# A change to a kernel

A Trainium2 kernel in raw Bass. Each change is traced through the code before it is run; then its result is given, and at the end why.

## The inputs

From the reference program:

~~~python
D_MODEL = 1024
BATCH = 1
SEQ = 128
DEPTH = 2
DEC_BATCH = 1
DEC_SEQ = 256
PAST_LEN = 128
GRID_W = 64
N_EVEN = (DEPTH + 1) // 2
N_ODD = DEPTH // 2
CONV_DIM = 512
CONV_K = 3
POOL_WINDOWS = (2, 4, 8, 16)
N_POOL = 4
POOL_DIM = 512
POOL_GROUP = POOL_DIM // N_POOL
EVEN_IN = 3 * CONV_DIM + POOL_DIM
EVEN_MIX = CONV_DIM + POOL_DIM
N_HEADS = 8
QK_NOPE = 128
QK_ROPE = 64
QK_HEAD = QK_NOPE + QK_ROPE
V_DIM = 128
Q_RANK = 384
KV_RANK = 256
ROPE_THETA = 10000.0
Q_BLOCK = 128
FNET_GROUPS = 4
FNET_GROUP_DIM = 64
FNET_DIM = FNET_GROUPS * FNET_GROUP_DIM
ODD_IN = Q_RANK + KV_RANK + QK_ROPE + FNET_DIM
ODD_MIX = N_HEADS * V_DIM + FNET_DIM
D_FF = 2816
N_EXPERTS = 8
TOP_K = 2
D_FF_EXPERT = 1792
ALPHA = (2 * DEPTH) ** 0.25
BETA = (8 * DEPTH) ** -0.25
LN_EPS = 1e-5
RMS_EPS = 1e-6
kernel_name = "hybrid_diffusion_prefix_trunk_step"
~~~

The reference program's inputs, by name, type and shape:

~~~text
x_prompt: float32 [1, 128, 1024]
x_sample: float32 [1, 256, 1024]
cache_ckv: float32 [1, 1, 128, 256]
cache_kpe: float32 [1, 1, 128, 64]
c: float32 [1, 1024]
c_ctx: float32 [1024]
ada_w: float32 [2, 1024, 6144]
ada_b: float32 [2, 6144]
ln_g: float32 [2, 2, 1024]
ln_b: float32 [2, 2, 1024]
ev_w_in: float32 [1, 1024, 2048]
ev_conv_w: float32 [1, 3, 512]
ev_pool_w: float32 [1, 4, 128, 128]
ev_pool_scale: float32 [1, 512]
ev_w_out: float32 [1, 1024, 1024]
ffn_w_gate: float32 [1, 1024, 2816]
ffn_w_up: float32 [1, 1024, 2816]
ffn_w_down: float32 [1, 2816, 1024]
od_w_in: float32 [1, 1024, 960]
od_q_norm: float32 [1, 384]
od_kv_norm: float32 [1, 256]
od_w_q_b: float32 [1, 384, 1536]
od_w_kv_b: float32 [1, 256, 2048]
od_fnet_w: float32 [1, 256, 256]
od_w_out: float32 [1, 1280, 1024]
moe_router: float32 [1, 1024, 8]
moe_w_gate: float32 [1, 8, 1024, 1792]
moe_w_up: float32 [1, 8, 1024, 1792]
moe_w_down: float32 [1, 8, 1792, 1024]
~~~

## The kernel

This version passes the check below. Parts that the changes do not touch are left out, as marked.

~~~python
from contextlib import ExitStack
import numpy as np
import concourse.bass as bass
from concourse import mybir
F32 = mybir.dt.float32
F32R = mybir.dt.float32r
I32 = mybir.dt.int32
ALU = mybir.AluOpType
ACT = mybir.ActivationFunctionType
AX = mybir.AxisListType
P = 128
D = 1024
KD = D // P
SEQ, DEC, PAST = 128, 256, 128
TOK = SEQ + DEC
NG = TOK // P
DEPTH = 2
# ... lines 18 to 25 left out
FG, FGD = 4, 64
# ... lines 27 to 31 left out
ALPHA = float((2 * DEPTH) ** 0.25)
LN_EPS, RMS_EPS = 1e-5, 1e-6
SCALE = float((NOPE + ROPE) ** -0.5)
SLOT = 6144
PANEL = SLOT // KD
NPANEL = 6 * D // PANEL
UCOL = 256
# ... lines 39 to 42 left out
TABLE = 16
def columns(parts):
    at, out = 0, {}
# ... lines 46 to 91 left out
        at = 0
# ... lines 93 to 103 left out
        n, at = self.n, self.n % RING
# ... lines 105 to 114 left out
        before = self.used[slot]
# ... lines 116 to 125 left out
def plan():
# ... lines 127 to 136 left out
    for p, s in zip(range(4, 8), (1, 2, 3, 1)):
        r.unit(("ada", NPANEL + p), s, 1)
# ... lines 139 to 141 left out
    r.unit(("odout", 1), 2, 1)
    pair = (list(r.landed), list(r.used))
# ... lines 144 to 149 stand in the diff
def build(nc, x_prompt, x_sample, cache_ckv, cache_kpe, c, c_ctx, ada_w, ada_b, ln_g, ln_b, ev_w_in, ev_conv_w,
          ev_pool_w, ev_pool_scale, ev_w_out, ffn_w_gate, ffn_w_up, ffn_w_down, od_w_in, od_q_norm, od_kv_norm,
# ... lines 152 to 154 left out
    with ctx:
        def sb(name, shape, dt=F32):
# ... lines 157 to 163 stand in the diff
        WS = nc.alloc_sbuf_tensor_at("sb_split_weights", [P, RING, 2, PIECE], F32R, offset=ring_at + 4 * SLOT)
        AS = nc.alloc_sbuf_tensor_at("sb_split_acts", [P, SLOT], F32R, offset=ring_at + 12 * SLOT)
        X = sb("x", [P, NG, D])
        HT = sb("ht", [P, KD, TOK])
        GB = sb("gate_rows", [P, 2, D])
        LG = sb("ln_gain", [P, D])
        LB = sb("ln_bias", [P, D])
# ... lines 171 to 181 stand in the diff
        scratch_at = nc.sbuf_base - 4 * SCRATCH
        PS = ctx.enter_context(nc.psum_tensor("ps", [P, 8, 512], F32))
        def cst(name, rows=P):
            at, n = BASE[name]
            return CST[0:rows, at:at + n]
        ident = cst("ident")
# ... lines 188 to 210 left out
        U, KDUP, QHT, CKT, FNW, GT = (r4(a, n) for a, n in ((U, NG), (KDUP, 4), (QHT, 3), (CKT, 2), (FNW, 2), (GT, 2)))
# ... lines 212 to 218 left out
        (HK, YACC, PM, PG, PT, ESIL, EH, YSB, POSA, GA, ROUT, MS) = carve(
            NG * D, NG * D, TOK, TOK, TOK, UCOL, UCOL, D, CODES * NG, CODES * NG, KD * NE, 900)
        HK, YACC, PM, PG, PT = (r4(a, n) for a, n in ((HK, NG), (YACC, NG), (PM, NG), (PG, NG), (PT, NG)))
        XES = AS[:, 0:2 * D].rearrange("p (s n) -> p s n", s=2)
# ... lines 223 to 248 stand in the diff
        pieces = Pieces()
        FF_FIRST = [pieces.take(2) for _ in range(4)] + [pieces.take(1)]
# ... lines 251 to 265 left out
        ADA_GROUPS = (range(0, NPANEL), range(NPANEL, NPANEL + 4), range(NPANEL + 4, 2 * NPANEL))
# ... lines 267 to 275 left out
        def more_items(eng):
            eng.wait_ge(tab_ready, 1)
# ... lines 278 to 281 left out
        def _(sp):
            def free(name):
                sl, _, before = ring.units[name]
                if before:
                    sp.wait_ge(used[sl], before)
# ... lines 287 to 289 left out
            def load(name, src):
                free(name)
                rows, n = src.shape
                panel(slot(name), src, n, rows // P, name)
            def raw_free(n, more=0):
                if isinstance(n, int) and n < RING:
                    return
                sp.wait_ge(lo_done, n - (RING - 1) + more)
            def gate_up_piece(piece, gate, up, more=0):
# ... lines 299 to 301 left out
                sp.dma_start(dst[:, :, 0:UCOL], gate).then_inc(raw_in[at], 16)
                sp.dma_start(dst[:, :, UCOL:2 * UCOL], up).then_inc(raw_in[at], 16)
            def down_piece(piece, down, free=False):
# ... lines 305 to 307 left out
                sp.dma_start(RAW[:, at, :], down).then_inc(raw_in[at], 16)
# ... lines 309 to 311 left out
            def ff_gate_up(piece, u, c):
                cols = bass.ds(u * UCOL, UCOL)
# ... lines 314 to 316 left out
            def moe_gate_up(piece, e, u, c, more=0):
                one, rows, cols = bass.ds(e, 1), slice(2 * c * P, (2 * c + 2) * P), slice(u * UCOL, (u + 1) * UCOL)
# ... lines 319 to 331 left out
            def ada(n):
# ... lines 333 to 339 stand in the diff
                    sp.dma_start(X[:, 0, :], x_prompt[0]).then_inc(x_in, 16)
                    sp.dma_start(X[:, 1:NG, :], x_sample[0].rearrange("(g p) d -> p g d", p=P)).then_inc(x_in, 16)
# ... lines 342 to 345 left out
            for n in ADA_GROUPS[1]:
                ada(n)
            sp.wait_ge(used[0], ring_before_ff[0])
# ... lines 349 to 358 left out
            sp.wait_ge(y_ps, 2 * NG)
# ... lines 360 to 369 left out
            with sp.Fori(0, NH // 2) as i:
                sp.wait_ge(used[3], i + pair_base[1][3])
# ... lines 372 to 377 left out
                for k in range(2):
                    sp.dma_start(WR[:, 3, 1152 + 256 * k:1408 + 256 * k].rearrange("p (h c) -> p h c", h=2),
                                 kvb[:, k, two, 0:NOPE]).then_inc(landed[3], 16)
                    sp.dma_start(WR[:, 3, 1664 + 256 * k:1920 + 256 * k].rearrange("p (h c) -> p h c", h=2),
                                 kvb[:, k, two, NOPE:NOPE + VD]).then_inc(landed[3], 16)
            moe_item(0, 0, 1)
            more = more_items(sp)
            with sp.Fori(0, more) as j:
                e = sp.value_load(TAB[0:1, bass.ds(j + 2 + TABLE, 1)], min_val=0, max_val=NE - 1)
# ... lines 387 to 393 stand in the diff
            sp.wait_ge(kv_out, 32)
# ... lines 395 to 428 stand in the diff
            pool.wait_ge(u_dve, 4)
            for g, win in enumerate(WINDOWS):
                pool.wait_ge(u_act, 8 + g + 1)
                src, width, step, bufs = UP[:, g, :], UW, 1, (SA, SBB)
                while step < win:
                    width -= step
                    dst = bufs[0]
                    ch(pool.tensor_tensor(dst[:, 0:width], src[:, 0:width], src[:, step:step + width], ALU.add))
                    src, bufs, step = dst, (bufs[1], bufs[0]), step * 2
                for tok, at, n in SEGU:
                    lo = at - win // 2
                    ch(pool.tensor_tensor(PP[:, g, tok:tok + n], src[:, lo:lo + n], ICNT[:, g, tok:tok + n], ALU.mult))
                for tok, at, n in SEGU:
                    last = pool.tensor_tensor(PP[:, g, tok:tok + n], PP[:, g, tok:tok + n], UP[:, g, at:at + n], ALU.subtract)
# ... lines 443 to 450 stand in the diff
            pool.dma_start(KVN, od_kv_norm[0].partition_broadcast(P)).then_inc(kvn_in, 16)
            pool.dma_start(FNW, od_fnet_w[0].rearrange("(k p) n -> p k n", p=P)).then_inc(fnw_in, 16)
# ... lines 453 to 463 stand in the diff
                if p == 0:
                    pool.wait_ge(odu, 2 * NG)
                last = pool.tensor_copy(KDUP[:, g if g == 0 else g + 1, b * ROPE:(b + 1) * ROPE],
                                        U[:, g, QR + KVR:QR + KVR + ROPE])
            last.then_inc(kd_ready, 1)
# ... lines 469 to 478 stand in the diff
            act.dma_start(ROWS[27:35, :], latent_cond).then_inc(rows_in, 16)
# ... lines 480 to 491 stand in the diff
                for q in (0, 1, 2, 3, 5):
                    g, half = divmod(q, 2)
                    cond = min(g, 1)
                    act.wait_ge(xt_t, 2 * NG * st + q + 1)
                    for b in range(4):
                        k = half * 4 + b
                        last = nc.scalar.activation(HT[:, k, g * P:(g + 1) * P], PS[:, q, b * P:(b + 1) * P], ACT.Identity,
                                                    scale=MT[:, l, (3 * j + 1) * KD + k, cond:cond + 1],
                                                    bias=MT[:, l, 3 * j * KD + k, cond:cond + 1])
# ... lines 501 to 511 left out
                    last.then_inc(u_act, 1)
            for g in range(NPOOL):
# ... lines 514 to 520 stand in the diff
                act.wait_ge(raw_in[at], land)
                if used_up is not None:
                    act.wait_ge(w_used, used_up)
                nc.scalar.copy(WS[:, at, 0, :], RAW[:, at, :]).then_inc(hi_done, 1)
            def ff_hidden(f, b):
                act.wait_ge(g_ps, f + 1)
                nc.scalar.activation(SIL, PS[:, 6, 0:TOK], ACT.Silu).then_inc(sil, 1)
                act.wait_ge(ff_h, f + 1)
                nc.scalar.copy(HFS[:, b, 0, :], HF).then_inc(fh_hi, 1)
            act.wait_ge(ht_d, 2)
            act.wait_ge(ht_a, 10)
            for k in range(KD):
                if k == 0:
                    act.wait_ge(mm_b, NPANEL + 4)
                nc.scalar.copy(HX[:, 0, k, :], HT[:, k, :]).then_inc(hx_hi, 1)
# ... lines 536 to 539 left out
            with act.Fori(0, FF_ITERS) as i:
                for b in range(2):
                    for c in range(RING):
                        high(ff_piece(i * 2 + b, c), ff_used(i * 2 + b, c))
# ... lines 544 to 550 stand in the diff
                act.wait_ge(odi_ps, q + 1)
                nc.scalar.copy(U[:, g, h * 480:(h + 1) * 480], PS[:, q, 0:480]).then_inc(odu, 1)
            act.wait_ge(odu, 2 * NG)
            for g in range(NG):
                for b, (lo, n) in enumerate(((0, QR), (QR, KVR))):
                    last = nc.scalar.activation(T[:, b * 512:b * 512 + n], U[:, g, lo:lo + n], ACT.Square,
                                                accum_out=SM[:, 40 + 3 * b + g:41 + 3 * b + g])
                    act_last = last
                    if (g, b) != (NG - 1, 1):
# ... lines 560 to 566 stand in the diff
                    ins = nc.scalar.activation(QHT[:, q, :], PS[:, q, 0:TOK], ACT.Identity, scale=COLS[:, 16 + q:17 + q])
                elif q < 5:
# ... lines 569 to 571 left out
                ins.then_inc(odt_a, 1)
            act.wait_ge(o_ready, 1)
            with act.Fori(0, NH // 2) as i:
# ... lines 575 to 577 left out
                for cc in range(NC6 + 2):
                    if cc < NC6:
                        n = P * (keys(COMBOS[cc][1])[1] - keys(COMBOS[cc][1])[0])
                        act.wait_ge(nmax, i * NC6 + cc + 1)
                        nc.scalar.activation(PB[:, cc % 2, 0:n], PS[:, cc % 2, 0:n], ACT.Exp, scale=SCALE,
                                             bias=SM[:, 104 + cc % 2:105 + cc % 2],
                                             accum_out=SM[:, 106 + cc % 2:107 + cc % 2]).then_inc(e_done, 1)
                    if cc >= 2:
                        b = cc - 2
# ... lines 587 to 593 stand in the diff
                act.wait_ge(hkt_ps, q + 1)
                nc.scalar.copy(HK[:, g, half * 512:(half + 1) * 512], PS[:, 1 + q, :]).then_inc(hk, 1)
            act.wait_ge(d_ready, 1)
            nc.scalar.activation(MS[:, 3:6], MS[:, 0:3], ACT.Exp).then_inc(ex_ready, 1)
            def dispatched(i):
                act.wait_ge(disp_ps, i + 1)
                nc.scalar.copy(XES[:, 0, :], PS[:, 4:6, :].rearrange("p a n -> p (a n)")).then_inc(xe_hi, 1)
            def y_out(i):
                act.wait_ge(yd, i)
                nc.scalar.copy(YSB, PS[:, 2:4, :].rearrange("p a n -> p (a n)")).then_inc(ysb, 1)
            def item(i, first):
                for u in range(UNITS_E):
                    v = i * UNITS_E + u
                    act.wait_ge(gu_ps, v + 1)
                    nc.scalar.activation(ESIL, PS[:, 0, 0:UCOL], ACT.Silu).then_inc(esil, 1)
# ... lines 609 to 614 left out
                    act.wait_ge(t_ps, v + 1)
                    nc.scalar.copy(EHS[:, 0, :], PS[:, 1, 0:UCOL]).then_inc(eht_hi, 1)
# ... lines 617 to 622 left out
            dispatched(0)
            item(0, True)
# ... lines 625 to 631 stand in the diff
            V = nc.vector
            for ct in range(4):
                V.memset(Z[:, ct, :], 0.0)
# ... lines 635 to 667 stand in the diff
                dve.wait_ge(sd_ready, n)
                ch(V.reciprocal(r, r))
                ch(V.tensor_tensor(w, v, r, ALU.mult))
                ch(V.tensor_tensor(w, w, r, ALU.mult))
                ch(V.tensor_scalar(w, w, -0.5, 1.5, ALU.mult, ALU.add))
# ... lines 673 to 693 stand in the diff
                    return PS[:, 2 * g:2 * g + 2, :].rearrange("p a n -> p (a n)")
                return y
            def modulate(st):
                l, j = divmod(st, 2)
                dve.wait_ge(mt_ready, l + 1)
                dve.wait_ge(xt_t, 2 * NG * st + 5)
# ... lines 700 to 727 left out
            def low(piece):
                n, at, _ = piece
                dve.wait_ge(hi_done, n + 1)
                V.tensor_tensor(WS[:, at, 1, :], RAW[:, at, :], WS[:, at, 0, :].bitcast(F32), ALU.subtract)\
                    .then_inc(lo_done, 1)
            def ff_hidden(f, b):
                dve.wait_ge(sil, f + 1)
                dve.wait_ge(up_ps, f + 1)
                if not (isinstance(f, int) and f == 0):
                    dve.wait_ge(fh_lo, f)
                V.tensor_tensor(HF, SIL, PS[:, 7, 0:TOK], ALU.mult).then_inc(ff_h, 1)
                dve.wait_ge(fh_hi, f + 1)
                V.tensor_tensor(HFS[:, b, 1, :], HF, HFS[:, b, 0, :].bitcast(F32), ALU.subtract).then_inc(fh_lo, 1)
            for k in range(KD):
                dve.wait_ge(hx_hi, k + 1)
                V.tensor_tensor(HX[:, 1, k, :], HT[:, k, :], HX[:, 0, k, :].bitcast(F32), ALU.subtract).then_inc(hx_lo, 1)
# ... lines 744 to 747 left out
            with dve.Fori(0, FF_ITERS) as i:
                for b in range(2):
                    for c in range(RING):
                        low(ff_piece(i * 2 + b, c))
# ... lines 752 to 758 stand in the diff
            f0 = QR + KVR + ROPE
            dve.wait_ge(ssq, 1)
            for g in range(NG):
                for b in range(FG):
                    at = 6 * (g * FG + b)
                    ch(V.bn_stats(T[:, at:at + 6], U[:, g, f0 + b * FGD:f0 + (b + 1) * FGD]))
                    ch(V.bn_aggr(T[:, 100 + at:102 + at], T[:, at:at + 6]))
# ... lines 766 to 773 stand in the diff
            dve.wait_ge(kvn_in, 16)
            for g in range(NG):
                last = V.scalar_tensor_tensor(U[:, g, QR:QR + KVR], U[:, g, QR:QR + KVR], SM[:, 85 + g:86 + g], KVN,
                                              ALU.mult, ALU.mult)
            last.then_inc(odn, 1)
            for g in range(NG):
                for b in range(FG):
                    j = g * FG + b
                    part = U[:, g, f0 + b * FGD:f0 + (b + 1) * FGD]
                    last = V.tensor_scalar(part, part, T[:, 100 + 6 * j:101 + 6 * j], SM[:, 88 + j:89 + j],
                                           ALU.subtract, ALU.mult)
            last.then_inc(odn, 1)
            def rope(x, ps, signal):
                ch(V.tensor_tensor(T[:, 512:768], x, odc("cos"), ALU.mult))
                ch(V.tensor_tensor(T[:, 768:1024], ps, odc("sin"), ALU.mult))
                V.tensor_tensor(x, T[:, 512:768], T[:, 768:1024], ALU.add).then_inc(signal, 1)
            dve.wait_ge(oddc_in, 32)
            dve.wait_ge(odt_a, 6)
            dve.wait_ge(rot_ps, 1)
            rope(KPT[:, 2 * P:4 * P], PS[:, 6, 0:DEC], kpt_ready)
            for q in range(4):
                j, seg = divmod(q, 2)
                dve.wait_ge(f1_ps, q + 1)
                dst = FA[:, j, 0:256] if seg == 0 else FA[:, j, 256:768]
                V.tensor_copy(dst, PS[:, q, 0:256 if seg == 0 else 512]).then_inc(fa, 1)
            for j in range(2):
                dve.wait_ge(f2_ps, j + 1)
                V.tensor_copy(FT[:, j, :], PS[:, 4 + j, 0:TOK]).then_inc(ft, 1)
# ... lines 802 to 806 left out
            with dve.Fori(0, NH // 2) as i:
# ... lines 808 to 815 left out
                for cc in range(NC6 + 3):
                    if cc < NC6:
# ... lines 818 to 821 left out
                        V.tensor_scalar(nm, mx, -SCALE, None, ALU.mult).then_inc(nmax, 1)
                    if 1 <= cc <= NC6:
# ... lines 824 to 827 left out
                        ch(V.reciprocal(SM[:, 110 + b % 2:111 + b % 2], den))
                        V.tensor_scalar(PB[:, b % 2, 0:n], PB[:, b % 2, 0:n], SM[:, 110 + b % 2:111 + b % 2], None,
                                        ALU.mult).then_inc(p_ready, 1)
                    if cc >= 3:
                        b = cc - 3
                        h, qt = COMBOS[b]
                        dve.wait_ge(o_ps, i * NC6 + b + 1)
# ... lines 835 to 841 stand in the diff
            take = lambda: MS[:, next(cut) + 4:][:, 0:24].rearrange("p (g e) -> p g e", g=NG)
            L, EQ, VI, K1, K2, L2, G, G2, M, PMX = (take() for _ in range(10))
# ... lines 844 to 846 left out
            dve.wait_ge(lg_ps, 1)
# ... lines 848 to 857 left out
            V.tensor_tensor(M, K1, K2, ALU.add).then_inc(m_ready, 1)
            V.tensor_tensor(MS[:, 0:3], m2, m1, ALU.subtract).then_inc(d_ready, 1)
            V.memset(YACC.rearrange("p a n -> p (a n)"), 0.0).then_inc(cb_done, 1)
            dve.wait_ge(ex_ready, 1)
# ... lines 862 to 867 left out
            dve.wait_ge(m_ready, 1)
            dve.wait_ge(pos_ps, 1)
# ... lines 870 to 875 left out
            last.then_inc(pos_ready, 1)
            row = lambda at, n: MS[0:1, at:at + n]
            EX, PF, IX, CB, TF = row(320, 16), row(336, 16), row(352, 16), row(370, 256), row(640, 33)
# ... lines 879 to 888 left out
            for b, name in enumerate(("cand_code", "cand_expert")):
                part = TF[:, 1 + TABLE * b:1 + TABLE * (b + 1)]
# ... lines 891 to 895 left out
            V.tensor_copy(TAB[:, :], TF).then_inc(tab_ready, 1)
            dve.wait_ge(pos_ready, 1)
# ... lines 898 to 907 left out
            def turned(i):
                dve.wait_ge(ptt_ps, i)
                V.tensor_copy(PT.rearrange("p a n -> p (a n)"), PS[:, 6, 0:TOK]).then_inc(pt_sb, 1)
            def combined(j, q):
                g, half = divmod(q, 2)
                y = YACC[:, g, half * 512:(half + 1) * 512]
                dve.wait_ge(cb_ps, j * 2 * NG + q + 1)
                V.tensor_tensor(y, PS[:, 6 + q % 2, :], y, ALU.add).then_inc(cb_done, 1)
            def dispatched(i):
                dve.wait_ge(xe_hi, i + 1)
                V.tensor_tensor(XES[:, 1, :], PS[:, 4:6, :].rearrange("p a n -> p (a n)"), XES[:, 0, :].bitcast(F32),
                                ALU.subtract).then_inc(xe_done, 1)
            def item(i, first, j=0):
                dve.wait_ge(disp_ps, i + 1)
# ... lines 922 to 924 left out
                for u in range(UNITS_E):
                    v = i * UNITS_E + u
                    dve.wait_ge(esil, v + 1)
                    V.tensor_tensor(EH, ESIL, PS[:, 0, UCOL:2 * UCOL], ALU.mult).then_inc(eh, 1)
# ... lines 929 to 934 left out
                    dve.wait_ge(eht_hi, v + 1)
                    V.tensor_tensor(EHS[:, 1, :], PS[:, 1, 0:UCOL], EHS[:, 0, :].bitcast(F32), ALU.subtract)\
                        .then_inc(eht_lo, 1)
                    for c in range(2, RING):
                        low(e_piece(v, c))
                    if u in (1, 2, 3) and not first:
                        if u == 1:
                            dve.wait_ge(cb_done, j * 2 * NG + 1)
# ... lines 943 to 951 left out
            one_hot(PG, more, True, pg_ready)
            turned(more + 1)
            dve.wait_ge(cb_done, more * 2 * NG + 1)
# ... lines 955 to 967 stand in the diff
                    pe.wait_ge(st_b, n + 1)
                    for k in range(PANEL // P):
                        last = tr(PS[:, 7, 384 + 2 * k:386 + 2 * k], STG[:, n % 2, k * P:(k + 1) * P], ident[0:2, 0:2])
# ... lines 971 to 973 left out
                for n in group:
                    w = slot(("ada", n)).rearrange("p (k n) -> p k n", k=KD)
                    wait_unit(pe, ("ada", n))
                    if n:
                        pe.wait_ge(st_a, n)
                    for h in range(2):
                        if h:
                            if n > group[0]:
                                turn(n - 1)
                                pe.wait_ge(cols_done, n)
                        for k in range(KD):
                            last = mm(PS[0:2, 6 + h, 0:384], SC[:, k, :], w[:, k, h * 384:(h + 1) * 384],
                                      start=(k == 0), stop=(k == KD - 1))
                            if (n, h, k) == (group[0], 0, 0) and after:
                                last.then_inc(used[after[0]], 1)
# ... lines 989 to 994 stand in the diff
                for q in range(2 * NG):
                    g, half = divmod(q, 2)
                    if half == 0:
                        pe.wait_ge(ln_x, NG * (st - 1) + g + 1) if st else pe.wait_ge(x_in, 32)
                    for b in range(4):
                        k = half * 4 + b
                        last = tr(PS[:, q, b * P:(b + 1) * P], X[:, g, k * P:(k + 1) * P], ident)
                        if (q, b) == (0, 0) and after:
                            release(last, after)
                    last.then_inc(xt_t, 1)
            def h_ready(st):
                pe.wait_ge(ht_a, 5 * (st + 1))
                pe.wait_ge(ht_d, st + 1)
# ... lines 1008 to 1025 left out
            pe.wait_ge(pw_in, 16)
# ... lines 1027 to 1070 left out
            def ff_gate_up(f, b, four):
                if not (isinstance(f, int) and f == 0):
                    pe.wait_ge(ff_h, f)
                for j, sig in enumerate((g_ps, up_ps)):
                    for k in range(KD):
                        if (b, j, k % 2) == (0, 0, 0):
                            pe.wait_ge(lo_done, four[k // 2][0] + 1)
                        if isinstance(f, int) and (f, j) == (0, 0):
                            pe.wait_ge(hx_lo, k + 1)
                        cols = slice(j * UCOL + b * P, j * UCOL + (b + 1) * P)
                        _, last = product(PS[:, 6 + j, 0:TOK], gate_up_w(four[k // 2], k, cols), halves(HX, k),
                                          k == 0, k == KD - 1)
                        if (b, j, k % 2) == (1, 1, 1) and k < KD - 1:
                            last.then_inc(w_used, 1)
                    last.then_inc(sig, 1)
            def ff_down(f, b, piece, start=False, stop=False, after=False):
                pe.wait_ge(fh_lo, f + 1)
# ... lines 1088 to 1148 left out
            for j in range(2):
                cols = slice(f0 + j * P, f0 + (j + 1) * P)
# ... lines 1151 to 1358 left out
~~~

## The check

Each version is built for the chip and then run in the instruction-level simulator with its race detector on. The run must end, and the outputs must be finite and agree with the reference within bounds. A version can fail by a data race, a semaphore race, a deadlock, NaN or inf, wrong values, a read of memory that it has not written, or a refusal by the build. The simulator fills memory that was never written with NaN and refuses most reads of bytes that still belong to an earlier tile. The race detector takes semaphore waits and drains, with what follows from them, as order. Queue order serves between TensorE's matmuls and transposes, except in the row-tile case below; on another engine it does not order a compute instruction's write after an earlier compute instruction's read, whatever the distance. It also counts as data races, when nothing orders them, two engines on one PSUM bank and 32-partition quadrant, reads included; two matmuls from different row tiles of one tiling mode into one bank and quadrant; and two Pool instructions in which different Q7 cores both read or both write the same 16 partitions, the cores being counted from each operand's start partition. A wait on an engine's compute instruction covers its earlier compute instructions. Most reads of SBUF or PSUM bytes last written under another tensor's name are refused, padding included.

## Change 1, to the kernel above

~~~diff
--- before.py
+++ after.py
@@ -144,6 +144,7 @@
     for i in range(NH // 2):
         r.unit(("pair", i), 3, PAIR_DMAS)
     return r, before_ff, pair
+NROWS = 35 + 2 * 4 * KD
 RING = 6
 PIECE = 1024
 PAIR_DMAS = 3 + 3 + 2 + 2
@@ -157,7 +158,7 @@
             return ctx.enter_context(nc.sbuf_tensor("sb_" + name, shape, dt))
         def sem(name):
             return ctx.enter_context(nc.semaphore(name))
-        mod_rows = nc.dram_tensor("mod_rows", (DEPTH, 2, 6 * D), F32, kind="Internal").ap()
+        gate_rows = nc.dram_tensor("gate_rows", (DEPTH, 4, D), F32, kind="Internal").ap()
         WR = sb("ring", [P, 4, SLOT])
         ring_at = nc.sbuf_base - 4 * 4 * SLOT
         RAW = WR[:, 0, :].rearrange("p (r n) -> p r n", r=RING)
@@ -171,11 +172,13 @@
         T = sb("temp", [P, D])
         CST = sb("constants", [P, BASE_ROWS.shape[1]])
         MT = sb("mod_cols", [P, DEPTH, 6 * KD, 2])
-        ROWS = sb("rows", [35, P])
-        COLS = sb("cols", [P, 35])
+        ROWS = sb("rows", [NROWS, P])
+        BROWS = sb("mod_bias_rows", [DEPTH * 6 * KD, P])
+        COLS = sb("cols", [P, NROWS])
+        BCOLS = sb("mod_bias", [P, DEPTH * 6 * KD])
         SC = sb("silu_cond", [P, KD, 2])
         STG = sb("mod_stage", [2, 2, PANEL])
-        BROW = sb("mod_bias", [2, PANEL])
+        GS = sb("gate_stage", [KD, 4, P])
         SM = sb("small", [P, 160])
         TAB = sb("item_table", [1, 1 + 2 * TABLE], I32)
         SCR = sb("scratch", [P, SCRATCH])
@@ -223,26 +226,25 @@
         EHS = AS[:, 2 * D:2 * D + 2 * UCOL].rearrange("p (s n) -> p s n", s=2)
         landed = [sem(f"landed{s}") for s in range(4)]
         used = [sem(f"used{s}") for s in range(4)]
-        names = """cst_in rows_in x_in brow_in stored0 stored1 lnp_in pw_in icnt_in oddc_in cache_in kvn_in
+        names = """cst_in rows_in x_in stored lnp_in pw_in icnt_in oddc_in cache_in kvn_in
             fnw_in rout_in out_done kv_out rows_t cols_ready sc_ready mm_a mm_b st_a st_b cols_t cols_done mt_ready
             xt_t ht_a ht_d u_ps u_act u_dve z_pad mix_conv pp_ready pm_ps mix_pool y_ps var_ready sd_ready ln_x
-            g_ps up_ps sil ff_h odi_ps odu ssq uvar usd odn kd_ready odt_ps odt_a rot_ps kpt_ready f1_ps fa f2_ps ft
+            g_ps up_ps sil ff_h odi_ps odu ssq odn kd_ready odt_ps odt_a rot_ps kpt_ready f1_ps fa f2_ps ft
             f3_ps gt pj_ps pj_a pj_d qrot_ps qp_ready s_ps nmax e_done p_ready pt_ps pt_ready o_ps o_ready
-            lg_ps hkt_ps hk d_ready ex_ready m_ready pos_ps tab_ready pos_ready q_ready
-            gu_ps esil eh t_ps eht yd ysb pg_ready ptt_ps pt_sb cb_ps cb_done mp_ready disp_ps xe_done
-            hi_done lo_done w_used hx_hi hx_lo fh_hi fh_lo xe_hi xe_lo eht_hi eht_lo
+            lg_ps hkt_ps hk d_ready ex_ready m_ready pos_ps tab_ready pos_ready
+            gu_ps esil eh t_ps yd ysb pg_ready ptt_ps pt_sb cb_ps cb_done mp_ready disp_ps xe_done
+            gates_t gates_out x_full hi_done lo_done w_used hx_hi hx_lo fh_hi fh_lo xe_hi eht_hi eht_lo
             dve_chain act_chain pool_chain""".split()
         s = {n: sem(n) for n in names}
-        (cst_in, rows_in, x_in, brow_in, stored0, stored1, lnp_in, pw_in, icnt_in, oddc_in, cache_in, kvn_in,
+        (cst_in, rows_in, x_in, stored, lnp_in, pw_in, icnt_in, oddc_in, cache_in, kvn_in,
          fnw_in, rout_in, out_done, kv_out, rows_t, cols_ready, sc_ready, mm_a, mm_b, st_a, st_b, cols_t, cols_done, mt_ready,
          xt_t, ht_a, ht_d, u_ps, u_act, u_dve, z_pad, mix_conv, pp_ready, pm_ps, mix_pool, y_ps, var_ready, sd_ready,
-         ln_x, g_ps, up_ps, sil, ff_h, odi_ps, odu, ssq, uvar, usd, odn, kd_ready, odt_ps, odt_a, rot_ps, kpt_ready,
+         ln_x, g_ps, up_ps, sil, ff_h, odi_ps, odu, ssq, odn, kd_ready, odt_ps, odt_a, rot_ps, kpt_ready,
          f1_ps, fa, f2_ps, ft, f3_ps, gt, pj_ps, pj_a, pj_d, qrot_ps, qp_ready, s_ps, nmax, e_done, p_ready, pt_ps,
          pt_ready, o_ps, o_ready, lg_ps, hkt_ps, hk, d_ready, ex_ready, m_ready, pos_ps, tab_ready, pos_ready,
-         q_ready, gu_ps, esil, eh, t_ps, eht, yd, ysb, pg_ready, ptt_ps, pt_sb, cb_ps, cb_done, mp_ready, disp_ps,
-         xe_done, hi_done, lo_done, w_used, hx_hi, hx_lo, fh_hi, fh_lo, xe_hi, xe_lo, eht_hi, eht_lo,
+         gu_ps, esil, eh, t_ps, yd, ysb, pg_ready, ptt_ps, pt_sb, cb_ps, cb_done, mp_ready, disp_ps,
+         xe_done, gates_t, gates_out, x_full, hi_done, lo_done, w_used, hx_hi, hx_lo, fh_hi, fh_lo, xe_hi, eht_hi, eht_lo,
          dve_chain, act_chain, pool_chain) = (s[n] for n in names)
-        stored = (stored0, stored1)
         raw_in = [sem(f"raw_in{r}") for r in range(RING)]
         ring, ring_before_ff, pair_base = plan()
         FF_ITERS = (UNITS_FF - 1) // 2
@@ -333,7 +335,7 @@
                 l, p = divmod(n, NPANEL)
                 load(("ada", n), ada_w[l, :, p * PANEL:(p + 1) * PANEL])
             sp.dma_start(CST[:, :], base_rows).then_inc(cst_in, 16)
-            sp.wait_ge(rows_in, 80)
+            sp.wait_ge(rows_in, 128)
             for n in ADA_GROUPS[0]:
                 ada(n)
                 if n == 1:
@@ -387,7 +389,7 @@
                 e_next = sp.value_load(TAB[0:1, bass.ds(j + 3 + TABLE, 1)], min_val=0, max_val=NE - 1)
                 moe_item(j + 1, e, e_next)
             for g in range(NG):
-                sp.wait_ge(ln_x, 3 * NG + g + 1)
+                sp.wait_ge(x_full, 3 * NG + g + 1)
                 out = y_prompt[0] if g == 0 else y_sample[0, (g - 1) * P:g * P, :]
                 sp.dma_start(out, X[:, g, :]).then_inc(out_done, 16)
             sp.wait_ge(out_done, 16 * NG)
@@ -395,34 +397,29 @@
         @block.gpsimd
         def _(pool):
             ch = Chain(pool, pool_chain)
-            def ada_io(group):
-                def bias(n):
-                    l, p = divmod(n, NPANEL)
-                    if n:
-                        pool.wait_ge(st_b, n)
-                        pool.wait_ge(st_a, n)
-                    pool.dma_start(BROW[:, :], ada_b[l, p * PANEL:(p + 1) * PANEL].partition_broadcast(2))\
-                        .then_inc(brow_in, 16)
-                for n in group:
-                    bias(n)
-                    l, p = divmod(n, NPANEL)
-                    pool.wait_ge(st_b, n + 1)
-                    pool.wait_ge(st_a, n + 1)
-                    pool.dma_start(mod_rows[l, :, p * PANEL:(p + 1) * PANEL], STG[:, n % 2, :])\
-                        .then_inc(stored[n % 2], 16)
+            def store_gates(l):
+                pool.wait_ge(gates_out, l + 1)
+                pool.dma_start(gate_rows[l].rearrange("a (k p) -> k a p", p=P), GS[:, :, :]).then_inc(stored, 16)
             def ln_params(l, j):
                 done = 2 * l + j
                 if done:
                     pool.wait_ge(ln_x, NG * done)
-                for b in range(2):
-                    pool.wait_ge(stored[b], 16 * NPANEL // 2 * (l + 1))
-                at = (3 * j + 2) * D
+                    pool.wait_ge(x_full, NG * done)
+                pool.wait_ge(stored, 16 * (l + 1))
                 pool.dma_start(LG[:, :], ln_g[l, j].partition_broadcast(P)).then_inc(lnp_in, 16)
                 pool.dma_start(LB[:, :], ln_b[l, j].partition_broadcast(P)).then_inc(lnp_in, 16)
-                pool.dma_start(GB[:, :, :], mod_rows[l, :, at:at + D].partition_broadcast(P)).then_inc(lnp_in, 16)
-            ada_io(ADA_GROUPS[0])
+                pool.dma_start(GB[:, :, :], gate_rows[l, 2 * j:2 * j + 2, :].partition_broadcast(P)).then_inc(lnp_in, 16)
+            def gain_bias(done):
+                pool.wait_ge(lnp_in, 48 * (done + 1))
+                for g in range(NG):
+                    pool.wait_ge(ln_x, NG * done + g + 1)
+                    if done < 2 * DEPTH - 1:
+                        pool.wait_ge(xt_t, 2 * NG * (done + 1) + 2 * g + 2)
+                    ch(pool.tensor_tensor(X[:, g, :], X[:, g, :], LG[:, :], ALU.mult))
+                    pool.tensor_tensor(X[:, g, :], X[:, g, :], LB[:, :], ALU.add).then_inc(x_full, 1)
             pool.dma_start(PW, ev_pool_w[0].rearrange("g c d -> c g d")).then_inc(pw_in, 16)
             pool.dma_start(ICNT, pool_inv.partition_broadcast(P)).then_inc(icnt_in, 16)
+            store_gates(0)
             ln_params(0, 0)
             pool.wait_ge(icnt_in, 16)
             pool.wait_ge(z_pad, 2)
@@ -443,8 +440,8 @@
                     if tok == 0:
                         ch(last)
                 last.then_inc(pp_ready, 1)
-            ada_io(ADA_GROUPS[1])
-            pool.wait_ge(ln_x, NG)
+            gain_bias(0)
+            ln_params(0, 1)
             pool.wait_ge(g_ps, 1)
             pool.dma_start(OC, odd_rows).then_inc(oddc_in, 16)
             pool.dma_start(DC, dft_rows).then_inc(oddc_in, 16)
@@ -453,11 +450,8 @@
             pool.dma_start(CK, cache_ckv[0, 0]).then_inc(cache_in, 16)
             for b in range(2):
                 pool.dma_start(KDUP[:, 1, b * ROPE:(b + 1) * ROPE], cache_kpe[0, 0]).then_inc(cache_in, 16)
-            pool.wait_ge(ln_x, NG)
-            pool.dma_start(LG[:, :], ln_g[0, 1].partition_broadcast(P)).then_inc(lnp_in, 16)
-            pool.dma_start(LB[:, :], ln_b[0, 1].partition_broadcast(P)).then_inc(lnp_in, 16)
-            pool.dma_start(GB[:, :, :], mod_rows[0, :, 5 * D:6 * D].partition_broadcast(P)).then_inc(lnp_in, 16)
-            ada_io(ADA_GROUPS[2])
+            store_gates(1)
+            gain_bias(1)
             ln_params(1, 0)
             for p in range(2 * NG):
                 g, b = divmod(p, 2)
@@ -469,10 +463,12 @@
             pool.wait_ge(odn, 2)
             pool.dma_start(new_ckv[0, 0], U[:, 0, QR:QR + KVR]).then_inc(kv_out, 16)
             pool.dma_start(new_kpe[0, 0], U[:, 0, QR + KVR:QR + KVR + ROPE]).then_inc(kv_out, 16)
-            ln_params(1, 1)
             pool.wait_ge(xt_t, 4 * 2 * NG)
             pool.dma_start(ROUT.rearrange("p (k e) -> p k e", k=KD),
                            moe_router[0].rearrange("(k p) e -> p k e", p=P)).then_inc(rout_in, 16)
+            gain_bias(2)
+            ln_params(1, 1)
+            gain_bias(3)
         @block.scalar
         def _(act):
             act.dma_start(ROWS[19:27, :], c_ctx.rearrange("(t p) -> t p", p=P)).then_inc(rows_in, 16)
@@ -480,12 +476,18 @@
             act.dma_start(ROWS[0:12, :], ev_conv_w[0].rearrange("k (t p) -> (k t) p", p=P)).then_inc(rows_in, 16)
             act.dma_start(ROWS[12:16, :], ev_pool_scale[0].rearrange("(t p) -> t p", p=P)).then_inc(rows_in, 16)
             act.dma_start(ROWS[16:19, :], od_q_norm[0].rearrange("(t p) -> t p", p=P)).then_inc(rows_in, 16)
+            act.dma_start(ROWS[35:67, :], ln_g.rearrange("l j (t p) -> (l j t) p", p=P)).then_inc(rows_in, 16)
+            act.dma_start(ROWS[67:99, :], ln_b.rearrange("l j (t p) -> (l j t) p", p=P)).then_inc(rows_in, 16)
+            act.dma_start(BROWS[:, :], ada_b.rearrange("l (t p) -> (l t) p", p=P)).then_inc(rows_in, 16)
             act.wait_ge(cols_ready, 1)
             nc.scalar.activation(SC[:, :, :].rearrange("p k c -> p c k"),
                                  COLS[:, 19:35].rearrange("p (c k) -> p c k", c=2), ACT.Silu).then_inc(sc_ready, 1)
             def sqrt_of(n, at, count):
                 act.wait_ge(var_ready, n)
                 nc.scalar.activation(SM[:, at + count:at + 2 * count], SM[:, at:at + count], ACT.Sqrt).then_inc(sd_ready, 1)
+            def sqrt_ln(n):
+                for g in range(NG):
+                    sqrt_of(n + g, 2 * g, 1)
             def modulate(st):
                 l, j = divmod(st, 2)
                 act.wait_ge(mt_ready, l + 1)
@@ -514,7 +516,7 @@
                 act.wait_ge(pm_ps, g + 1)
                 nc.scalar.activation(MIX[:, 4 + g, :], PS[:, 6 + g % 2, 0:TOK], ACT.Identity,
                                      scale=COLS[:, 12 + g:13 + g]).then_inc(mix_pool, 1)
-            sqrt_of(1, 0, NG)
+            sqrt_ln(1)
             modulate(1)
             def high(piece, used_up):
                 n, at, land = piece
@@ -544,7 +546,7 @@
                     ff_hidden(i * 4 + (2 + 2 * b), 0)
                     ff_hidden(i * 4 + (3 + 2 * b), 1)
             high(FF_LAST, FF_LAST_USED)
-            sqrt_of(2, 0, NG)
+            sqrt_ln(4)
             modulate(2)
             for q in range(2 * NG):
                 h, g = divmod(q, NG)
@@ -560,7 +562,7 @@
                         act_last.then_inc(act_chain, 1)
                         act.wait_ge(act_chain, 2 * g + b + 1)
             act_last.then_inc(ssq, 1)
-            sqrt_of(3, 64, 18)
+            sqrt_of(7, 64, 18)
             for q in range(6):
                 act.wait_ge(odt_ps, q + 1)
                 if q < 3:
@@ -587,7 +589,7 @@
                         n = P * (keys(COMBOS[b][1])[1] - keys(COMBOS[b][1])[0])
                         act.wait_ge(pt_ps, i * NC6 + b + 1)
                         nc.scalar.copy(PTB[:, b % 2, 0:n], PS[:, 2 + b % 2, 0:n]).then_inc(pt_ready, 1)
-            sqrt_of(4, 0, NG)
+            sqrt_ln(8)
             modulate(3)
             for q in range(2 * NG):
                 g, half = divmod(q, 2)
@@ -625,7 +627,7 @@
             with act.Fori(0, more) as j:
                 item(j + 1, False)
             y_out(more + 1)
-            sqrt_of(5, 0, NG)
+            sqrt_ln(11)
         @block.vector
         def _(dve):
             ch = Chain(dve, dve_chain)
@@ -635,33 +637,48 @@
                 V.memset(UP[:, ct, :], 0.0).then_inc(z_pad, 1) if ct >= 2 else V.memset(UP[:, ct, :], 0.0)
             dve.wait_ge(z_pad, 2)
             dve.wait_ge(rows_t, 1)
-            V.tensor_copy(COLS[:, :], PS[:, 0, 0:35]).then_inc(cols_ready, 1)
+            V.tensor_copy(COLS[:, :], PS[:, 0, 0:NROWS]).then_inc(cols_ready, 1)
+            ch(V.tensor_copy(BCOLS[:, :], PS[:, 0, NROWS:NROWS + DEPTH * 6 * KD]))
+            for l in range(DEPTH):
+                for j in range(2):
+                    at = (6 * l + 3 * j + 1) * KD
+                    last = V.tensor_scalar(BCOLS[:, at:at + KD], BCOLS[:, at:at + KD], 1.0, None, ALU.add)
+            ch(last)
             def ada(group):
                 def cols(n):
                     l, p = divmod(n, NPANEL)
                     k = PANEL // P
+                    at = l * 6 * KD + p * k
                     dve.wait_ge(cols_t, n + 1)
-                    V.tensor_copy(MT[:, l, p * k:(p + 1) * k, :],
-                                  PS[:, 7, 384:384 + 2 * k].rearrange("p (k c) -> p k c", c=2)).then_inc(cols_done, 1)
+                    V.tensor_tensor(MT[:, l, p * k:(p + 1) * k, :], PS[:, 7, 384:384 + 2 * k].rearrange("p (k c) -> p k c", c=2),
+                                    BCOLS[:, at:at + k].unsqueeze(2).broadcast_to([P, k, 2]), ALU.add).then_inc(cols_done, 1)
                 for n in group:
                     dve.wait_ge(mm_a, n + 1)
-                    dve.wait_ge(brow_in, 16 * (n + 1))
                     if n >= 2:
-                        dve.wait_ge(stored[n % 2], 16 * (n // 2))
                         dve.wait_ge(cols_t, n - 1)
-                    V.tensor_tensor(STG[:, n % 2, 0:384], PS[0:2, 6, 0:384], BROW[:, 0:384], ALU.add).then_inc(st_a, 1)
+                    V.tensor_copy(STG[:, n % 2, 0:384], PS[0:2, 6, 0:384]).then_inc(st_a, 1)
                     if n > group[0]:
                         cols(n - 1)
                     dve.wait_ge(mm_b, n + 1)
-                    V.tensor_tensor(STG[:, n % 2, 384:768], PS[0:2, 7, 0:384], BROW[:, 384:768], ALU.add)\
-                        .then_inc(st_b, 1)
+                    V.tensor_copy(STG[:, n % 2, 384:768], PS[0:2, 7, 0:384]).then_inc(st_b, 1)
                 cols(group[-1])
                 l, p = divmod(group[-1], NPANEL)
                 if p == NPANEL - 1:
+                    dve.wait_ge(gates_t, l + 1)
+                    V.tensor_copy(GS[:, :, :], PS[0:KD, 6, :].rearrange("k (a p) -> k a p", a=4)).then_inc(gates_out, 1)
                     dve.wait_ge(cols_done, group[-1] + 1)
                     for j in range(2):
-                        part = MT[:, l, (3 * j + 1) * KD:(3 * j + 2) * KD, :]
-                        last = V.tensor_scalar(part, part, 1.0, None, ALU.add)
+                        done = 2 * l + j
+                        if done:
+                            lg, lb = (COLS[:, at + (done - 1) * KD:at + done * KD].unsqueeze(2).broadcast_to([P, KD, 2])
+                                      for at in (35, 67))
+                            shift, scale = (MT[:, l, (3 * j + i) * KD:(3 * j + i + 1) * KD, :] for i in range(2))
+                            tmp = T[:, 0:2 * KD].rearrange("p (k c) -> p k c", c=2)
+                            ch(V.tensor_tensor(tmp, scale, lb, ALU.mult))
+                            ch(V.tensor_tensor(shift, shift, tmp, ALU.add))
+                            last = V.tensor_tensor(scale, scale, lg, ALU.mult)
+                            if j == 0:
+                                ch(last)
                     last.then_inc(mt_ready, 1)
             def rsqrt(n, at, count):
                 v, r, w = SM[:, at:at + count], SM[:, at + count:at + 2 * count], SM[:, 112:112 + count]
@@ -673,21 +690,28 @@
                 ch(V.tensor_tensor(r, r, w, ALU.mult))
             def layer_norm(st, n_sd, y_of):
                 dve.wait_ge(lnp_in, 48 * (st + 1))
-                for g in range(NG):
+                def residual(g):
+                    x = X[:, g, :]
                     y = y_of(g)
+                    if st:
+                        dve.wait_ge(x_full, NG * (st - 1) + g + 1)
                     ch(V.tensor_tensor(T[:, :], y, GB[:, min(g, 1), :], ALU.mult))
-                    ch(V.scalar_tensor_tensor(X[:, g, :], X[:, g, :], ALPHA, T[:, :], ALU.mult, ALU.add))
+                    ch(V.scalar_tensor_tensor(x, x, ALPHA, T[:, :], ALU.mult, ALU.add))
                     for b in range(2):
                         ch(V.bn_stats(SM[:, 16 + 6 * b:22 + 6 * b], X[:, g, b * 512:(b + 1) * 512]))
                     ch(V.bn_aggr(SM[:, 28 + 2 * g:30 + 2 * g], SM[:, 16:28]))
-                V.tensor_scalar(SM[:, 0:NG], SM[:, 29:29 + 2 * NG:2], LN_EPS, None, ALU.add).then_inc(var_ready, 1)
-                rsqrt(n_sd, 0, NG)
-                for g in range(NG):
+                    V.tensor_scalar(SM[:, 2 * g:2 * g + 1], SM[:, 29 + 2 * g:30 + 2 * g], LN_EPS, None, ALU.add).then_inc(var_ready, 1)
+                def normalise(g):
                     x = X[:, g, :]
-                    ch(V.tensor_scalar(x, x, SM[:, 28 + 2 * g:29 + 2 * g], SM[:, NG + g:NG + g + 1], ALU.subtract, ALU.mult))
-                    ch(V.tensor_tensor(x, x, LG[:, :], ALU.mult))
-                    V.tensor_tensor(x, x, LB[:, :], ALU.add).then_inc(ln_x, 1)
-                dve.wait_ge(ln_x, NG * (st + 1))
+                    dve.wait_ge(var_ready, n_sd + g)
+                    rsqrt(n_sd + g, 2 * g, 1)
+                    V.tensor_scalar(x, x, SM[:, 28 + 2 * g:29 + 2 * g], SM[:, 2 * g + 1:2 * g + 2], ALU.subtract, ALU.mult)\
+                        .then_inc(ln_x, 1)
+                residual(0)
+                for g in range(1, NG):
+                    residual(g)
+                    normalise(g - 1)
+                normalise(NG - 1)
             def y_psum(st):
                 def y(g):
                     dve.wait_ge(y_ps, NG * st + g + 1)
@@ -752,7 +776,7 @@
                     ff_hidden(i * 4 + (2 + 2 * b), 0)
                     ff_hidden(i * 4 + (3 + 2 * b), 1)
             low(FF_LAST)
-            layer_norm(1, 2, y_psum(1))
+            layer_norm(1, 4, y_psum(1))
             ada(ADA_GROUPS[2])
             modulate(2)
             dve.wait_ge(odu, 2 * NG)
@@ -766,8 +790,8 @@
             ch(V.tensor_scalar(SM[:, 64:67], SM[:, 40:43], 1.0 / QR, RMS_EPS, ALU.mult, ALU.add))
             ch(V.tensor_scalar(SM[:, 67:70], SM[:, 43:46], 1.0 / KVR, RMS_EPS, ALU.mult, ALU.add))
             V.tensor_scalar(SM[:, 70:82], T[:, 101:101 + 72:6], LN_EPS, None, ALU.add).then_inc(var_ready, 1)
-            dve.wait_ge(var_ready, 3)
-            rsqrt(3, 64, 18)
+            dve.wait_ge(var_ready, 7)
+            rsqrt(7, 64, 18)
             for g in range(NG):
                 last = V.tensor_scalar(U[:, g, 0:QR], U[:, g, 0:QR], SM[:, 82 + g:83 + g], None, ALU.mult)
             last.then_inc(odn, 1)
@@ -835,7 +859,7 @@
                         V.tensor_copy(HT[:, bass.ds(i * 2 + h, 1), qt * P:(qt + 1) * P],
                                       PS[:, 4 + b % 2:5 + b % 2, 0:P]).then_inc(o_ready, 1)
             ch.n = base + per * (NH // 2)
-            layer_norm(2, 4, y_psum(2))
+            layer_norm(2, 8, y_psum(2))
             modulate(3)
             b3 = lambda a: a.unsqueeze(2).broadcast_to([P, NG, NE])
             cut = iter(range(8, 900, 24))
@@ -955,13 +979,15 @@
             for q in range(2 * NG):
                 combined(more, q)
             dve.wait_ge(cb_done, more * 2 * NG + (2 * NG + 1))
-            layer_norm(3, 5, lambda g: YACC[:, g, :])
+            layer_norm(3, 11, lambda g: YACC[:, g, :])
         @block.tensor
         def _(pe):
             mm, tr = nc.tensor.matmul, nc.tensor.transpose
             pe.wait_ge(cst_in, 16)
-            pe.wait_ge(rows_in, 80)
-            tr(PS[:, 0, 0:35], ROWS[:, :], ident[0:35, 0:35]).then_inc(rows_t, 1)
+            pe.wait_ge(rows_in, 128)
+            nb = DEPTH * 6 * KD
+            tr(PS[:, 0, NROWS:NROWS + nb], BROWS[:, :], ident[0:nb, 0:nb])
+            tr(PS[:, 0, 0:NROWS], ROWS[:, :], ident[0:NROWS, 0:NROWS]).then_inc(rows_t, 1)
             def ada(group, after=None):
                 def turn(n):
                     pe.wait_ge(st_a, n + 1)
@@ -989,6 +1015,14 @@
                         last.then_inc((mm_a, mm_b)[h], 1)
                 turn(group[-1])
                 pe.wait_ge(cols_done, group[-1] + 1)
+                l, p = divmod(group[-1], NPANEL)
+                if p == NPANEL - 1:
+                    pe.wait_ge(st_a, group[-1] + 1)
+                    for j in range(2):
+                        for cond in range(2):
+                            at = (2 * j + cond) * P
+                            last = tr(PS[0:KD, 6, at:at + P], MT[:, l, (3 * j + 2) * KD:(3 * j + 3) * KD, cond], ident)
+                    last.then_inc(gates_t, 1)
             def release(ins, name):
                 ins.then_inc(used[ring.units[name][0]], 1)
             def x_turned(st, after=None):
~~~

### Trace

1. The diff in order.
- `NROWS` = 35+2*4*8 = 99. DRAM `mod_rows` becomes `gate_rows` (2,4,1024).
- SBUF: `ROWS` and `COLS` widened; `BROWS`, `BCOLS`, `GS` added; `BROW` removed.
- Semaphores: `brow_in`, `stored0/1`, `uvar`, `usd`, `q_ready`, `eht`, `xe_lo` go; `stored`, `gates_t`, `gates_out`, `x_full` come.
- SP: `rows_in` 128; outputs wait on `x_full`.
- Pool: `ada_io` removed; `store_gates` and `gain_bias` added; `ln_params` moved.
- ACT: three row DMAs; `sqrt_ln` gives one sqrt per group.
- DVE: `BCOLS`, bias added in `cols`, gain and bias folded into `MT`, `layer_norm` pipelined per group.
- PE: a second start transpose; gate transposes into bank 6.

2. Sizes. `BROW` frees 3072 bytes per partition. `BROWS` takes 512, `COLS` grows 256, `BCOLS` takes 384 and `GS` 4*128*4 = 2048: 3200, so net growth is 128 bytes. The whole total cannot be formed from the printed lines. All new sizes are multiples of 4.

3. Are all rows written before the transposes? The `ROWS` DMAs cover 0:12, 12:16, 16:19, 19:27, 27:35, 35:67 and 67:99. `BROWS` has 2*48 = 96 rows from `ada_b`. Eight DMAs give 8*16 = 128, the full count that PE and SP await. Outputs are bank 0 columns 99:195 and 0:99, within 512. Neither transpose accumulates, so clearing the bank's written bits does no harm.

4. `BCOLS` is copied after `cols_ready` is raised. Could PE write bank 0 during that copy? Ada matmuls use banks 6 and 7, and panel 1 waits `st_a` 1, a later DVE instruction. `x_turned(0)` writes bank 0; its call is in left-out lines, while the ada definitions and the `after` release suggest it follows group 0. Nothing printed shows a conflict. `ch` after the copy precedes the +1 writes; `ch(last)` covers all four. Scale starts at (6l+3j+1)*8 = 8, 32, 56, 80, correct.

5. Staging by panel. n=0 and n=1 use slots 0 and 1. n=2 reuses slot 0 after `cols_t` 1, when panel 0 has been transposed; n=15 waits `cols_t` 14, covering panel 13. The DMA that read `STG` is gone, so its `stored` wait is not missed. In `cols`, PSUM [128,6,2] is added to `BCOLS` broadcast to [128,6,2]: one PSUM input, legal. Offset l*48+p*6 matches `ada_b` order.

6. Gates. Groups end at n=7, 11 and 15; only 7 and 15 have p=7. PE waits `cols_done` 8, then `st_a` 8, so DVE has read bank 6 and written `MT`. Four transposes produce [8,128] at columns 0, 128, 256 and 384. DVE waits `gates_t` after issuing `cols(group[-1])`, so there is no cycle. It copies to `GS[k,a,p]`; Pool waits `gates_out` and stores to `gate_rows[l]` as a=2j+cond. Index `2*j:2*j+2` fetches both conditions.

7. Can `GS` for l=1 overwrite bytes still being stored for l=0? DVE passed `lnp_in` 48 in LN 0; those DMAs were issued after Pool waited `stored` 16. The write is ordered. Could PE reuse bank 6 before the DVE copy? `x_turned` uses only banks 0 to 5, and `h_ready` waits `ht_d`, raised by later DVE work. That closes this reuse on the printed path.

8. Folding. For l=0, j=0 is skipped and j=1 uses `done-1` = 0; for l=1 the indices are 1 and 2. shift + scale*bias uses the old scale, already holding +1; then scale*gain. The reads of `tmp` and the old scale are chained before `scale` is written. `COLS` was written by DVE before an earlier `ch`. ACT waits `mt_ready` l+1. Stage 0 reads raw X and needs no fold, so the arithmetic agrees.

9. Per-group sqrt counts. LN 0 raises `var_ready` 1 to 3, LN 1 4 to 6, the odd block 7, LN 2 8 to 10, LN 3 11 to 13. ACT calls `sqrt_ln(1)`, `(4)`, `sqrt_of(7)`, `(8)`, `(11)`: same numbers for `sd_ready`. Does DVE stall before producing the next variance? Order is residual 0, residual 1, normalise 0, residual 2, normalise 1, normalise 2. `normalise(0)` needs only `sd_ready` 1, which needs `var_ready` 1. ACT then waits for 2, already issued, and 3 comes after normalise 0. There is no cycle.

10. Hazards within LN. `T`, `SM[16:28]` and X are chained in each residual. `normalise` reads `SM[28+2g]` unchained; the next LN rewrites it only after later chain waits, which cover earlier DVE instructions. The same closes the removed final `ln_x` wait. The Trainium skill warns that a Vector engine DRAIN does not protect a same-engine read-after-write; here the chain semaphores do.

11. Earlier `ln_x` lets PE transpose group 0 while residual 2 reads PSUM. PE writes banks 0 and 1, which residual 0 consumed; residual 2 reads 4 and 5. Group 1's transposes into 2 and 3 wait for normalise 1. The Trainium skill makes collisions a matter of bank and quadrant; the banks differ.

12. Pool rewrites X in place. PE must have read the normalised version: for done=0, g=0 the wait is `xt_t` 8, after q=0 and q=1 of stage 1; g=2 gives 12. For done=2 the values are 20, 22 and 24. The multiply is chained before the add, and all operands start at partition 0, so each Q7 core keeps its own partitions. DVE's next residual waits `x_full`: stage 1 for 1 to 3, stage 3 for 7 to 9. SP waits 10 to 12 after `gain_bias(3)`, which has no transpose to await.

13. `ln_params` reuse. For done=1 it waits `ln_x` 3 (DVE finished with `GB`) and `x_full` 3 (Pool finished with `LG`, `LB`). `x_full` implies Pool saw `lnp_in` 48, so later increments cannot fill an earlier wait; done=3 waits 9 and 9.

14. Pool order against deadlock. `gain_bias(0)` and `ln_params(0,1)` precede the `g_ps` wait, so LN 1 gets its data. `store_gates(1)` follows DVE's LN 1, already supplied. `gain_bias(1)` and `ln_params(1,0)` come before `KDUP`; `gain_bias(2)` and `ln_params(1,1)` follow the router DMA and supply LN 3. PW and ICNT loads now start at once. Their placement is in left-out lines, but they belong to the first scratch layout, in which DVE also clears `Z` and `UP` at start.

15. The riskiest new access is Pool's write of X beside PE's transposes, closed by `pool.wait_ge(xt_t, 2 * NG * (done + 1) + 2 * g + 2)`; DVE's return is closed by `x_full`. Remaining doubt lies in left-out uses and the 128 bytes. The forecast is a pass.

Verdict before the run: it passes the check (chance of passing: 82 in 100).

### Result

The version passed the check.

## Why change 1 passed

A near version failed with a data race:

~~~text
RaceCondition: Single-core race (core 0)
WRITE(sb_x) without proper synchronization with prior op READ(sb_x) that updates out_done to 16, but this WRITE only waited on out_done >= 0. The prior op is SDMA packets on HWDGE queue of SP (qSPDynamicHW) engines 0,1,2,3,4,5,6,7,8,9,10,11,12,13,14,15 (#887 on engine 0).
Prior Instruction I-863 :  SP DMACopy wait:S[ln_x]>=10 out=[dt.float32@out_0_set:[[1024, 128], [1, 1024]]] in=[dt.float32@sb_x_set:[[3072, 128], [1, 1024]]] queue=qSPDynamicHW mode=Copy oob_is_err=True cce_op=AluOpType.bypass single_packet=False ant_dge_precooked=True  update:S[out_done]+=16
[cut]
~~~

From that version to this one:

~~~diff
--- before.py
+++ after.py
@@ -390,5 +390,5 @@
                 moe_item(j + 1, e, e_next)
             for g in range(NG):
-                sp.wait_ge(ln_x, 3 * NG + g + 1)
+                sp.wait_ge(x_full, 3 * NG + g + 1)
                 out = y_prompt[0] if g == 0 else y_sample[0, (g - 1) * P:g * P, :]
                 sp.dma_start(out, X[:, g, :]).then_inc(out_done, 16)
~~~

The change moves the last two layer-norm steps, gain and bias, from the Vector engine to Pool. `ln_x` now means only that `normalise` has written X; the final value exists when `gain_bias` raises `x_full`. The place most easily missed is the reader outside the layer norm: the output store. It now waits `sp.wait_ge(x_full, 3 * NG + g + 1)`, that is 10, 11 and 12, and `gain_bias(3)` raises `x_full` to exactly those values, one per group, from its last write of each group.

The near version kept `sp.wait_ge(ln_x, 3 * NG + g + 1)`. Its message shows the store of `sb_x` with `wait:S[ln_x]>=10`, followed by a WRITE(sb_x) that had waited on `out_done >= 0` only. The writer is cut off; it is likely a Pool operation of `gain_bias(3)`, whose waits are `lnp_in` and `ln_x` and, for the last stage, no `xt_t`. The store could thus read X while Pool rewrote it.

The deciding rule comes from the message and the check: a compute engine's write after an SP DMA's read needs a wait between them. Inside the kernel, `xt_t` holds Pool behind PE's transposes, and `x_full` holds the next `residual` behind Pool.

On a chip. No chip run of this version is shown, and a pass in the simulator leaves that open.

The trace in hindsight. The forecast was right. Step 12 decided it: it recounted `x_full` 10 to 12 for SP and saw that `gain_bias(3)` "has no transpose to await". The counts in steps 3, 9 and 12 recompute correctly. Step 15 named the `xt_t` wait as the riskiest place; the near version's run concerns the output wait instead, which step 12 had covered. Step 4 rested partly on the left-out call of `x_turned`, and step 14 on left-out scratch layouts for the early PW and ICNT loads. The pass settles both for the checker, along with the unformed space total of step 2.

To carry over. When the last writes of a buffer move to another engine, check that every later reader, the output DMA included, waits on the new writer's semaphore at the right count, and that the new writer waits for readers of the intermediate value.
